# A change to a kernel

A Trainium2 kernel in Tile. Each change is traced through the code before it is run; then its result is given, and at the end why.

## The inputs

From the reference program:

~~~python
D_MODEL = 1024
BATCH = 1
SEQ = 1024
DEPTH = 2
GRID_W = 64
CTX_LEN = 256
N_EVEN = (DEPTH + 1) // 2
N_ODD = DEPTH // 2
NORM_EPS = 1e-6
A_HEADS = 12
A_KV_HEADS = 4
A_HEAD_DIM = 64
A_GROUP = A_HEADS // A_KV_HEADS
A_Q_W = A_HEADS * A_HEAD_DIM
A_KV_W = A_KV_HEADS * A_HEAD_DIM
ROPE_THETA = 10000.0
Q_BLOCK = 128
B_DIM = 512
B_CONV_WIDTH = 31
EVEN_IN = A_Q_W + 2 * A_KV_W + 2 * B_DIM
EVEN_MIX = A_Q_W + B_DIM
C_DIM = 512
C_ORDER = 2
C_SHORT = 3
C_EMB = 33
C_FILTER_HIDDEN = 64
C_FAST_DECAY = 0.3
C_SLOW_DECAY = 1.5
C_DECAY_TARGET = 1e-2
C_IN = (C_ORDER + 1) * C_DIM
D_HEADS = 4
D_KEY_DIM = 128
D_VAL_DIM = 128
D_FORGET = D_HEADS * D_KEY_DIM
D_DIM = D_HEADS * D_VAL_DIM
D_CHUNK = 32
D_IN = 3 * D_FORGET + 2 * D_DIM
ODD_IN = C_IN + D_IN
ODD_MIX = C_DIM + D_DIM
D_FF = 2816
FFN_CONV_WIDTH = 3
kernel_name = 'hybrid_dit_gqa_conformer_hyena_hgrn2'
~~~

The reference program's inputs, by name, type and shape:

~~~text
x: float32 [1, 1024, 1024]
c: float32 [1, 1024]
ctx: float32 [1, 256, 1024]
c_ctx: float32 [1024]
ada_w: float32 [2, 1024, 6144]
ada_b: float32 [2, 6144]
norm1_g: float32 [2, 1024]
norm2_g: float32 [2, 1024]
final_g: float32 [1024]
ev_w_in: float32 [1, 1024, 2304]
ev_q_gain: float32 [1, 64]
ev_k_gain: float32 [1, 64]
ev_conv_w: float32 [1, 31, 512]
ev_conv_b: float32 [1, 512]
ev_ln_g: float32 [1, 512]
ev_ln_b: float32 [1, 512]
ev_w_out: float32 [1, 1280, 1024]
od_w_in: float32 [1, 1024, 4096]
od_short_w: float32 [1, 3, 1536]
od_short_b: float32 [1, 1536]
od_filt_w1: float32 [1, 33, 64]
od_filt_b1: float32 [1, 64]
od_filt_w2: float32 [1, 64, 64]
od_filt_b2: float32 [1, 64]
od_filt_w3: float32 [1, 64, 2048]
od_filt_freq: float32 [1, 64]
od_hyena_skip: float32 [1, 2, 512]
od_lower_bound: float32 [2, 2, 512]
od_gnorm_g: float32 [1, 128]
od_w_out: float32 [1, 1024, 1024]
ffn_w_up: float32 [2, 1024, 5632]
ffn_conv_w: float32 [2, 3, 5632]
ffn_conv_b: float32 [2, 5632]
ffn_w_down: float32 [2, 2816, 1024]
~~~

## The kernel

This version passes the check below. Parts that the changes do not touch are left out, as marked.

~~~python
import math
from contextlib import ExitStack, contextmanager
import numpy as np
import concourse.bass as bass
import concourse.tile as tile
from concourse import mybir
from concourse.masks import make_identity
F32 = mybir.dt.float32
F32R = mybir.dt.float32r
AF = mybir.ActivationFunctionType
ALU = mybir.AluOpType
AX = mybir.AxisListType
PSUM = bass.MemoryType.PSUM
P = 128
D = 1024
KD = D // P
TC = 256
TL = 1024
T = TC + TL
# ... lines 20 to 25 left out
GAP = 15
UL = TC + GAP + TL
# ... lines 28 to 31 left out
        self.parts, self.at, self.n = [], {}, 0
    def add(self, name, a):
        a = np.asarray(a)
        assert a.shape[0] == P
        a = a.reshape(P, -1)
        self.at[name] = (self.n, a.shape[1])
        self.parts.append(a)
        self.n += a.shape[1]
# ... lines 40 to 55 left out
def constants():
# ... lines 57 to 105 left out
    st = np.zeros(T + 8, f32)
    st[0::32] = 1.0
    a["reset"] = np.ascontiguousarray(np.broadcast_to(st, (P, T + 8)))
    return a
def layout(i):
# ... lines 111 to 113 left out
    a["adaw"] = np.ascontiguousarray(
# ... lines 115 to 178 left out
class Side:
    def __init__(self):
        self.gens, self.owed = [], 0.0
    def add(self, g):
        self.gens.append(g)
    def run(self, us):
        self.owed += us
        while self.gens and self.owed > 0:
            try:
                self.owed -= next(self.gens[0])
            except StopIteration:
                self.gens.pop(0)
        if not self.gens:
            self.owed = 0.0
    def drain(self):
        self.run(1e9)
# ... lines 195 to 201 left out
class Kern:
    def __init__(self, tc, ctx, ins, at):
        self.tc, self.nc, self.ctx, self.i, self.at = tc, tc.nc, ctx, ins, at
        self.dbg = {}
    def pool(self, name, bufs=1, space=None, stack=None, side=None):
# ... lines 207 to 214 left out
    def setup(self):
# ... lines 216 to 221 left out
        self.st = self.pool("st", bufs=2)
# ... lines 223 to 240 left out
    def psum(self, name, nL, nb, ns=0):
# ... lines 242 to 245 left out
        if ns:
            self.s_ps()
# ... lines 248 to 250 left out
    def b_ps(self, name="bp", dt=F32):
        return self.ps.tile([P, 512], dt, name=name, tag="b", bufs=self.nb)
    def s_ps(self, name="sp"):
        return self.ps.tile([P, 512], F32, name=name, tag="s", bufs=self.ns)
    def a_ps(self, name="ap"):
        return self.ps.tile([P, 512], F32, name=name, tag="a", bufs=1)
    @contextmanager
    def later(self, n):
        p = self.tc.cur_priority
        self.tc.cur_priority = p + n
        yield
        self.tc.cur_priority = p
    def wunit(self, src, cols=1024):
        nc = self.nc
        raw = self.wp.tile([P, self.wu], F32, name="wraw", tag="wraw", bufs=self.nraw)
        hi = self.wp.tile([P, self.wu], F32R, name="whi", tag="whi", bufs=self.nw)
        lo = self.wp.tile([P, self.wu], F32R, name="wlo", tag="wlo", bufs=self.nw)
        nc.sync.dma_start(out=raw[:, :cols], in_=src)
        nc.scalar.copy(hi[:, :cols], raw[:, :cols])
        nc.gpsimd.tensor_tensor(out=lo[:, :cols], in0=raw[:, :cols], in1=hi[:, :cols].bitcast(F32),
                                op=ALU.subtract)
        return hi, lo
    def mm3(self, out, lh, ll, rh, rl, first, last):
        mm = self.nc.tensor.matmul
        mm(out, lhsT=lh, rhs=rh, start=first, stop=False)
        mm(out, lhsT=lh, rhs=rl, start=False, stop=False)
        mm(out, lhsT=ll, rhs=rh, start=False, stop=last)
    def silu_c(self):
        nc = self.nc
        self.sc = self.cst.tile([P, KD, 32], F32, name="sc")
        nc.vector.memset(self.sc, 0.0)
        nc.scalar.activation(self.sc[:, :, 0:2], self.col("cT", KD, 2), AF.Silu)
    def ada_set(self, l, s, buf, psf, N=1024, js=(0, 1, 2, 3)):
        for _ in self.ada_gen(l, s, buf, psf, N, js):
            pass
    def ada_gen(self, l, s, buf, psf, N, js=(0, 1, 2, 3)):
        nc = self.nc
        ps = psf("adaps")
        for k in range(KD):
            for a in range(0, 2048, N):
                if a // 512 not in js:
                    continue
                w = buf()[:, :N]
                nc.sync.dma_start(out=w, in_=self.i["adaw"][l, s, k, a // 1024][:, a % 1024:a % 1024 + N])
                for b in range(0, N, 512):
                    i = js.index((a + b) // 512)
                    nc.tensor.matmul(ps[32 * i:32 * i + 32, :], lhsT=self.sc[:, k, :],
                                     rhs=w[:, b:b + 512], start=(k == 0), stop=(k == KD - 1),
                                     tile_position=(0, 32 * i))
            yield 1.0
        R = 32 * len(js)
        sb = self.st.tile([P, 512], F32, name="adasb", tag="row", bufs=1)
        nc.scalar.copy(sb[:R], ps[:R])
        pt = psf("adapt")
        for b in range(4):
            nc.tensor.transpose(pt[:, b * R:(b + 1) * R], sb[:R, b * P:(b + 1) * P], self.ident[:R, :R])
        src = pt[:, :4 * R].rearrange("p (b j c) -> p j b c", b=4, c=32)[:, :, :, 0:2]
        bias = self.col(f"adab{l}", 48, 2)[:, s * 16:(s + 1) * 16, :].rearrange("p (j b) c -> p j b c", j=4)
# ... lines 309 to 318 stand in the diff
                nc.sync.dma_start(out=w, in_=self.i["adaw"][l, s, k, j // 2][:, j % 2 * 512:j % 2 * 512 + 512])
                for i, c in enumerate(cs):
                    f = self.sc[:, k, c:c + 1]
                    if k == 0 or pool:
                        t = pool() if k else a[i]
                        (nc.gpsimd if pool else nc.vector).tensor_scalar(out=t, in0=w, scalar1=f, scalar2=None, op0=ALU.mult)
                        if k:
                            self.add(a[i], a[i], t, pool=True)
                    else:
                        self.stt(a[i], w, f, a[i])
                yield 0.7 * len(cs)
            ps = psf("adv")
            n = len(cs)
            for b in range(4):
                for i in range(n):
                    nc.tensor.matmul(ps[:, b * n + i:b * n + i + 1], lhsT=a[i][:, b * P:(b + 1) * P],
                                     rhs=self.ones[:, 0:1], start=True, stop=True)
            m = slice(s * 16 + 4 * j, s * 16 + 4 * j + 4)
            self.add(self.modT[l][:, m, cs[0]:cs[-1] + 1], ps[:, :4 * n].rearrange("p (b c) -> p b c", c=n),
                     bias[:, m, cs[0]:cs[-1] + 1])
    def ada_A(self, l, j, ks=slice(0, KD), cs=(0, 1)):
        nc = self.nc
        m = self.modT[l][:, (1 + 3 * j) * KD:(2 + 3 * j) * KD, :]
        g = self.col(f"n{j + 1}g{l}")
        for c in cs:
            nc.vector.scalar_tensor_tensor(out=self.A[l][j][:, ks, c], in0=m[:, ks, c], scalar=1.0, in1=g[:, ks],
                                           op0=ALU.add, op1=ALU.mult)
    def mod(self, l, j, k, c):
        return self.modT[l][:, j * KD + k, c:c + 1]
    def rsqrt(self, ms, n):
        r = self.st.tile([P, n], F32, name="rs_r", bufs=10)
        self.nc.gpsimd.tensor_tensor(out=r, in0=ms, in1=self.mhalf[:, :n], op=ALU.pow)
        return r
    def ss_add(self, acc, x, k, N, scratch=None, last=False):
        sq = acc
        if k:
            sq = (scratch("sq") if scratch else self.st.tile([P, 512], F32, name="sq", tag="sq", bufs=3))[:, :N]
        self.nc.scalar.activation(sq, x, AF.Square)
        if k and not last:
            self.add(acc, acc, sq, pool=True)
        return sq
    def ss_finish(self, parts, N, count, psf=None, pb=None):
        nc = self.nc
        psf = psf or self.b_ps
        n = N // P
        sums = psf("sums")
        for j in range(n):
            for i, p in enumerate(parts):
                nc.tensor.matmul(sums[:, j:j + 1], lhsT=p[:, j * P:(j + 1) * P], rhs=self.ones[:, 0:1],
                                 start=(i == 0), stop=(i == len(parts) - 1))
        ms = self.st.tile([P, 4], F32, name="ms")
        nc.vector.tensor_scalar(out=ms[:, :n], in0=sums[:, :n], scalar1=1.0 / count, scalar2=EPS,
                                op0=ALU.mult, op1=ALU.add)
        r = self.rsqrt(ms[:, :n], n)
        pb = psf("rsb") if pb is None else pb
        for j in range(n):
            nc.tensor.transpose(pb[:, j * P:(j + 1) * P], r[:, j:j + 1].to_broadcast([P, P]), self.ident)
        return pb
    def rs_rows(self, chunks, N, count, psf=None, pb=None, scratch=None):
        acc = (scratch("acc") if scratch else self.st.tile([P, 512], F32, name="sq", tag="sq", bufs=3))[:, :N]
        for k, x in enumerate(chunks):
            sq = self.ss_add(acc, x, k, N, scratch, k == len(chunks) - 1)
        return self.ss_finish((acc, sq), N, count, psf, pb)
    TT = ((0, TC, 0), (TC, 512, 1), (TC + 512, 512, 1))
    TTL = ((0, 512, 1), (512, 512, 1))
    def norm_h(self, l, j, x, hh, hl, tts, pbs, fp=None, ks=range(KD)):
        nc = self.nc
        for (o, N, lat), pb in zip(tts, pbs):
            cc = 1 - lat
            for k in ks:
                if not fp:
                    t = self.st.tile([P, 512], F32, name="nt", tag="sq", bufs=3)[:, :N]
                else:
                    if k % 2 == 0:
                        tt = fp.tile([P, hh[0].shape[1]], F32, name="nt", tag="fc", bufs=2)
                    t = tt[:, k % 2 * 512:k % 2 * 512 + N]
                h, lo = hh[k][:, o:o + N], hl[k][:, o:o + N]
                nc.vector.scalar_tensor_tensor(out=t, in0=x[k][:, o:o + N], scalar=self.A[l][j][:, k, cc:cc + 1],
                                               in1=pb[:, :N], op0=ALU.mult, op1=ALU.mult)
                b = self.mod(l, 3 * j, k, cc)
                if k % 2:
                    nc.scalar.activation(t, t, AF.Identity, bias=b)
                    nc.scalar.copy(h, t)
                    self.add(lo, t, h.bitcast(F32), ALU.subtract, pool=True)
                else:
# ... lines 404 to 410 stand in the diff
        tiles = list(enumerate(tts))
        cuts = (0,) + tuple(c % len(tts) for c in cuts) + (len(tts),)
        for group in (tiles[a:b] for a, b in zip(cuts, cuts[1:])):
            ss = [accs(n)[:, :t[1][1]] for n, t in enumerate(group)]
            for m in range(KD):
                wk = weights(m)
                if len(group) == 1 and self.ns and m % 2:
                    ps = self.b_ps("pj")
                elif group[0][1][1] < 512 and len(group) == 1:
                    ps = self.s_ps("pj")
                else:
                    ps = self.lat_ps("pj")
                for n, (i, (o, N, lat)) in enumerate(group):
                    out = ps[:, 512 * n:512 * n + N]
                    for k in range(K):
                        lh, ll = wk(k)
                        self.mm3(out, lh, ll, hs[k][0][:, o:o + N], hs[k][1][:, o:o + N], k == 0, k == K - 1)
# ... lines 428 to 433 stand in the diff
                    pb = self.s_ps("rsb")
                pb = self.ss_finish((ss[n], sq[n]), N, D, pb=pb)
                if not self.ns:
                    r = self.wp.tile([P, 512], F32, name="rsr", tag="rsr", bufs=2)
                    self.nc.scalar.copy(r[:, :N], pb[:, :N])
                    pb = r
                pbs.append(pb)
        return pbs
    def split(self, hi, lo, src, dve=False):
        (self.nc.vector.tensor_copy if dve else self.nc.scalar.copy)(hi, src)
        self.nc.vector.tensor_tensor(out=lo, in0=src, in1=hi.bitcast(F32), op=ALU.subtract)
    def dense(self, wk, h, which=(0, 1)):
        lo = h[0][0].shape[1] - TL
        pc = self.b_ps("dc") if 0 in which else None
        pl = self.lat_ps("dl") if 1 in which else None
        K = len(h)
        if pc is not None:
            for k in range(K):
                lh, ll = wk(k)
                self.mm3(pc[:, :TC], lh, ll, h[k][0][:, :TC], h[k][1][:, :TC], k == 0, k == K - 1)
        if pl is not None:
            for n in range(2):
                o = lo + 512 * n
                for k in range(K):
                    lh, ll = wk(k)
                    self.mm3(pl[:, 512 * n:512 * n + 512], lh, ll, h[k][0][:, o:o + 512],
                             h[k][1][:, o:o + 512], k == 0, k == K - 1)
        return pc, pl
    def layer0(self):
        nc = self.nc
        self.nw, self.nraw, self.nb, self.nL = 3, 2, 2, 2
        keep = ExitStack()
        with ExitStack() as sa:
            hpool = self.pool("hA", stack=sa)
            ha = [[hpool.tile([P, TC + 512], F32R, name=f"h{m}{k}") for k in range(KD)] for m in "hl"]
            self.wp = self.pool("wpA", stack=sa)
            with ExitStack() as sx:
                xp = self.pool("xA", stack=sx, side="right")
                with ExitStack() as s0:
                    tp = self.pool("tA", stack=s0)
                    x = [xp.tile([P, T], F32, name=f"x{k}") for k in range(KD)]
                    def half(n):
                        self.ada_set(0, 0, lambda: tp.tile([P, 512], F32, name="adaw", tag="adaw", bufs=26), self.b_ps,
                                     512, (n, 2 + n))
                        self.ada_A(0, 0, slice(4 * n, 4 * n + 4))
                    acc = sq = tp.tile([P, T], F32, name="acc")
                    for k in range(KD):
                        nc.sync.dma_start(out=x[k], in_=self.i["xT"][k])
                        if k:
                            sq = tp.tile([P, T], F32, name="sq", tag="sq", bufs=2)
                        nc.scalar.activation(sq, x[k], AF.Square)
                        if k:
                            self.add(acc, acc, sq)
                    lat = self.lat_ps("rsl")
                    pbs = [None, lat[:, :512], lat[:, 512:]]
                    pbs = [self.ss_finish([acc[:, o:o + N]], N, D, pb=pb)
                           for pb, (o, N, _) in zip(pbs, self.TT)]
                    half(0)
                    ready = [self.glu(0, 1), self.glu(0, 0)]
                    half(1)
                hpool = self.pool("hB", stack=sa)
                adp = self.pool("adA", stack=sa)
                self.qkg, self.rgc, self.rgs = (adp.tile([P] + sh, F32, name=n) for n, sh in
                                                (("qkg", [2, 32, 2]), ("rgc", [8, 2, 32, 2]), ("rgs", [8, 2, 32, 2])))
                hb = [[hpool.tile([P, 512], F32R, name=f"h{m}{k}") for k in range(KD)] for m in "hl"]
                hh, hl = ([Two(*p) for p in zip(ha[i], hb[i])] for i in range(2))
                for n in range(2):
                    self.norm_h(0, 0, x, hh, hl, self.TT, pbs, ks=range(4 * n, 4 * n + 4))
            if "h0" in self.dbg:
                for k in range(KD):
                    nc.sync.dma_start(out=self.dbg["h0"][k], in_=hh[k].parts[0].bitcast(F32))
            h = list(zip(hh, hl))
            c2 = self.pool("cvB", stack=keep, side="right")
            c1 = self.pool("cvA", stack=sa, side="right")
            self.rope_tables(c1)
            conv = [None] * 4
# ... lines 510 to 516 stand in the diff
                if c is not None:
# ... lines 518 to 524 stand in the diff
                    nc.sync.dma_start(out=self.dbg["z"][b, i], in_=zs[b][i])
        self.pss.close()
        self.oc = ExitStack()
        with ExitStack() as sb:
            early = self.attention_all(zs, sb, conv, c2, side, keep)
        self.ws = ExitStack()
        self.wp = self.pool("wp", stack=self.ws)
        self.psum("ps0", 2, 2, 2)
        self.nraw = 2
        for nm, c0, n in (("att", 0, 6), ("cy", 6, 4)):
            if nm in self.dbg:
                for c in range(n):
                    nc.sync.dma_start(out=self.dbg[nm][c], in_=self.od[c0 + c])
        self.xs = ExitStack()
        xp = self.pool("xp", stack=self.xs)
        with ExitStack() as sc:
            oh = self.pool("oh", stack=sc)
            order = (6, 7, 8, 9, 0, 1, 2, 3, 4, 5)
            x = [xp.tile([P, T], F32, name=f"x{k}") for k in range(KD)]
            def unit(m):
                return self.wunit(self.i["wo0"][m].rearrange("p k c -> p (k c)"))
            def unit_tail(m):
# ... lines 547 to 552 stand in the diff
            def weights(m):
                nonlocal tail
                if ready:
                    w = ready.pop()
                else:
                    if m % 4 == 0:
                        tail = unit_tail(m)
                    w = unit(m)
                tl = tail
                def wk(i):
                    k = order[i]
                    if k < 8:
                        return tuple(t[:, k * P:(k + 1) * P] for t in w)
                    a = ((m % 4) * 2 + k - 8) * P
                    return tuple(t[:, a:a + P] for t in tl)
# ... lines 568 to 580 stand in the diff
    def l0_conv(self, c, h, c1, c2, side, ready):
        nc = self.nc
        wg = ready.pop(0) if ready else self.glu(c, 1)
        pg = self.dense(lambda k: tuple(t[:, k * P:(k + 1) * P] for t in wg), h)
        u = (c1 if c < 2 else c2).tile([P, UL], F32, name="u", tag="u", bufs=2)
        uc, ul = u[:, :TC], u[:, TC + GAP:]
        nc.vector.memset(u[:, TC:TC + GAP], 0.0)
        nc.scalar.activation(uc, pg[0][:, :TC], AF.Sigmoid)
        nc.scalar.activation(ul, pg[1], AF.Sigmoid)
        side.run(self.RC)
        wa = ready.pop(0) if ready else self.glu(c, 0)
        pa = self.dense(lambda k: tuple(t[:, k * P:(k + 1) * P] for t in wa), h)
        nc.vector.tensor_tensor(out=uc, in0=pa[0][:, :TC], in1=uc, op=ALU.mult)
        nc.vector.tensor_tensor(out=ul, in0=pa[1], in1=ul, op=ALU.mult)
        side.run(self.RC)
        if c in self.DEFER:
            return u
        acc = c2.tile([P, UL], F32, name=f"conv{c}")
        side.add(self.conv_taps(c, u, acc, c2))
        return acc
    def conv_taps(self, c, u, acc, pool):
        nc = self.nc
        w = self.col("cw", 4, CW)
        nc.vector.tensor_scalar(out=acc, in0=u, scalar1=w[:, c, 15:16], scalar2=self.col("cb")[:, c:c + 1],
                                op0=ALU.mult, op1=ALU.add)
        taps = [j for j in range(CW) if j != 15]
        n = self.PTAPS[c]
        pt = taps[::len(taps) // n][:n] if n else []
        if n:
            acc2 = pool.tile([P, UL], F32, name="acc2", tag="acc2", bufs=1)
            nc.gpsimd.memset(acc2, 0.0)
        for j in pt + [j for j in taps if j not in pt]:
            s = j - 15
            a, b = max(0, -s), min(UL, UL - s)
            if j in pt:
                t = pool.tile([P, UL], F32, name="ctap", tag="ctap", bufs=3)
                nc.scalar.activation(t[:, a:b], u[:, a + s:b + s], AF.Copy, scale=w[:, c, j:j + 1])
                nc.gpsimd.dma_start(out=acc2[:, a:b], in_=t[:, a:b], accum_op=ALU.add)
            else:
                for o in range(a, b, self.VCUT):
                    e = min(b, o + self.VCUT)
                    self.stt(acc[:, o:e], u[:, o + s:e + s], w[:, c, j:j + 1], acc[:, o:e])
            yield 0.3 if j in pt else 1.45
        if n:
            self.add(acc, acc, acc2)
        if "conv" in self.dbg:
            nc.sync.dma_start(out=self.dbg["conv"][c], in_=acc)
    def rope_tables(self, pool):
        nc = self.nc
        g = self.qkg
        nc.sync.dma_start(out=g.rearrange("p a d e -> p (a d e)"), in_=self.i["qkg"])
        nc.vector.tensor_scalar(out=g[:, 0], in0=g[:, 0], scalar1=0.125, scalar2=None, op0=ALU.mult)
        cs, sn = (pool.tile([P, 8, 32], F32, name=n, tag="z", bufs=8) for n in ("rcos", "rsin"))
        nc.sync.dma_start(out=cs, in_=self.i["rcos"])
        nc.sync.dma_start(out=sn, in_=self.i["rsin"])
        for i in range(2):
            for e in range(2):
                self.add(self.rgc[:, :, i, :, e], cs, g[:, i, :, e].unsqueeze(1).to_broadcast([P, 8, 32]), ALU.mult)
# ... lines 639 to 641 left out
    def l0_block(self, blk, h, pool, side):
# ... lines 643 to 645 left out
        for i in range(2):
            d = self.dr.tile([P, 5, 256], F32, name=f"zd{blk}{i}")
            out.append(d)
            for jj in range(5):
# ... lines 650 to 661 left out
                side.run(self.RV if blk == 4 else self.RB)
# ... lines 663 to 667 left out
                ms = self.st.tile([P, 4], F32, name="qkms", bufs=10)
# ... lines 669 to 676 left out
                if j < 2:
                    for hs, a, n in qk:
                        self.add(zr[:, hs], zr[:, hs], self.qkg[:, a].unsqueeze(1).to_broadcast([P, n, 32, 2]), ALU.mult)
                else:
                    t0 = pool.tile([P, 4, 32, 2], F32, name="rt0", tag="rt0", bufs=2)
                    for hs, a, n in qk:
                        sn, cs = (t[:, j - 2, a].unsqueeze(1).to_broadcast([P, n, 32, 2]) for t in (self.rgs, self.rgc))
                        self.add(t0[:, hs], zr[:, hs, :, ::-1], sn, ALU.mult)
                        self.add(zr[:, hs], zr[:, hs], cs, ALU.mult)
# ... lines 686 to 690 left out
    def load_split(self, pool, srcs, n, cut, bufs=4):
        out = []
        a = 0
        for b in cut:
            for k, src in enumerate(srcs):
# ... lines 696 to 698 left out
                y = pool.tile([P, cut[0]], F32, name="ysrc", tag="ysrc", bufs=bufs)[:, :b - a]
# ... lines 700 to 707 left out
    def ysrc(self, pool):
        return pool.tile([P, TC + 512], F32, name="ysrc", tag="ysrc", bufs=2)
    def load_early(self, pool, chunks):
        for src, (hi, lo) in chunks:
            for a, b in ((0, TC + 512), (TC + 512, T)):
                y = self.ysrc(pool)[:, :b - a]
# ... lines 714 to 719 left out
    def l0_ln(self, conv, pool):
        nc = self.nc
        def scratch(name):
            return pool.tile([P, UL], F32, name=name, tag="ctap", bufs=3)[:, :512]
        def psf(name):
            return self.pa.tile([P, 512], F32, name=name, tag="pt", bufs=self.npt)
        for (o, N, lat) in self.TT:
            oc = o + GAP * lat
            mu = psf("mu")
# ... lines 729 to 734 left out
            pb = self.rs_rows([conv[c][:, oc:oc + N] for c in range(4)], N, 512, psf, scratch=scratch)
            yield 2.0
            for c in range(4):
                t = scratch("nt")
# ... lines 739 to 752 left out
    def attention_all(self, zs, sb, conv, pool, side, keep):
# ... lines 754 to 764 left out
        more = Side()
# ... lines 766 to 768 left out
        at, n = 0.0, 0
# ... lines 770 to 790 left out
        for c in self.DEFER:
            u = conv[c]
            conv[c] = ab.tile([P, UL], F32, name=f"conv{c}")
# ... lines 794 to 798 left out
        for _, _, g, gen in steps:
            if g == seen:
                seen += 1
                if g % 2 == 0:
                    side.drain()
# ... lines 804 to 807 left out
                if g in (3, 5, 7):
                    if early is None:
                        more.drain()
                        keep.close()
                        oc = self.pool("ocs", stack=self.oc, side="right")
                        self.ysrc(oc)
# ... lines 814 to 818 left out
            side.run(self.SIDE)
            more.run(self.MORE)
        more.drain()
        while self.late:
            self.late.pop(0)()
# ... lines 824 to 831 left out
    def stack_gen(self, g, zs, gr):
# ... lines 833 to 846 left out
        for (j0, n) in ((0, 2), (2, 4), (6, 4)):
# ... lines 848 to 859 left out
            cs = slice(j0 * P, (j0 + n) * P)
            for s in range(5):
# ... lines 862 to 865 left out
                nc.scalar.copy(q[:, s, cs] if s < 3 else k1[:, cs] if s == 3 else k2[:, cs], pt[:, :n * P])
# ... lines 867 to 872 left out
        at = ((0, TL), (T + TC, T))
# ... lines 874 to 896 left out
    def value_steps(self, u, state):
# ... lines 898 to 905 left out
        for b in range(nb):
# ... lines 907 to 915 left out
            pl = self.st.tile([P, 512], F32R, name="pl", tag="sq", bufs=3)
# ... lines 917 to 940 left out
            if len(self.late) > self.DELAY:
                self.late.pop(0)()
            yield
    npr, DELAY = 4, 2
    def ffn(self, l, x, h, which=(0, 1), side=None):
        nc = self.nc
        def up(f):
            cs = []
            for vg in range(2):
# ... lines 950 to 952 left out
                c = self.fp.tile([P, W], F32, name="fc", tag="fc", bufs=2)
# ... lines 954 to 964 left out
                cs.append(c)
            v, g = cs
            nc.scalar.activation(g, g, AF.Silu)
            nc.vector.tensor_tensor(out=v, in0=v, in1=g, op=ALU.mult)
            gh, gl = ((self.gp or self.fp).tile([P, v.shape[1]], F32R, name="gs", tag="gs", bufs=4) for _ in range(2))
# ... lines 970 to 976 left out
        def up_last(f):
# ... lines 978 to 988 left out
            def ends(vg, out, ps):
                N = out.shape[1]
# ... lines 991 to 993 left out
            g = self.fp.tile([P, W], F32, name="fc", tag="fc", bufs=2)
# ... lines 995 to 1003 left out
            gs = [(self.gp or self.fp).tile([P, W], F32R, name="gs", tag="gs", bufs=4) for _ in range(2)]
            if 0 in which:
                v = self.fp.tile([P, W], F32, name="fc", tag="fc", bufs=2)[:, :o]
# ... lines 1007 to 1015 left out
            vs = [self.st.tile([P, 512], F32, name="fv", tag="sq", bufs=3)[:, :H] for _ in range(2)]
# ... lines 1017 to 1026 left out
        for f in range(NF):
            fs.append((up_last if f == NF - 1 else up)(f))
            if side:
                side.run(8.5)
# ... lines 1031 to 1033 left out
        if side:
            side.drain()
        return self.project(lambda m: lambda k: tuple(t[:, m * P:(m + 1) * P] for t in w[k]), fs[NF - 2:], x, l, 5,
                            self.TT if 0 in which else self.TTL,
                            lambda n: self.fp.tile([P, 512], F32, name="ssacc", tag=("tot", "w3h")[n]),
                            cuts=range(1, len(which) + 1))
    def add(self, out, a, b, op=ALU.add, pool=False):
        (self.nc.gpsimd if pool else self.nc.vector).tensor_tensor(out=out, in0=a, in1=b, op=op)
# ... lines 1042 to 1045 left out
    def radix_fwd(self, x, pool, n2=3, n4=3, nab=2, pmp=False):
        N = x.shape[-1]
# ... lines 1048 to 1088 left out
    def radix_inv(self, Y, pool, n2=3, n4=3, t2="r2", t4="r4"):
        N = Y.shape[-1]
# ... lines 1091 to 1103 left out
        al, be, bg = tmp(2), tmp(2), tmp(2)
# ... lines 1105 to 1150 left out
    def filters(self, fp):
        nc = self.nc
        CN = 256
        self.sdd = [[self.dr.tile([P, 8, 512], F32, name=f"sdd{o}{i}") for i in range(2)] for o in range(2)]
        self.invd = self.dr.tile([P, 2, 512], F32, name="invd")
        def tmp(name, p=P, dt=F32):
            return self.st.tile([p, 512], dt, name=name, tag="sq", bufs=3)
        hd = self.dr.tile([P, TL], F32, name="hd")
        w12 = fp.tile([64, 128], F32, name="w12", tag="fhs", bufs=2)
# ... lines 1160 to 1162 left out
        c2 = float(np.float32(2 * math.pi - 6.28125))
        c3 = float(2 * math.pi - 6.28125 - c2)
        pi = float(np.nextafter(np.float32(math.pi), np.float32(0)))
        for n in range(2):
# ... lines 1167 to 1169 left out
            for li in range(2):
                ps = self.s_ps("fps")
# ... lines 1172 to 1178 left out
                for cc in (c1, c2, c3):
# ... lines 1180 to 1183 left out
            hs = tmp("fhs", P, F32R)
            nc.scalar.copy(hs[0:64], arg)
            nc.vector.tensor_tensor(out=hs[64:128], in0=arg, in1=hs[0:64].bitcast(F32), op=ALU.subtract)
            nc.sync.dma_start(out=hd[:, c], in_=hs.bitcast(F32))
            yield 2.0
        for o in range(2):
            for hf in range(2):
                cs = slice(hf * CN, hf * CN + CN)
                wraw = tmp("w3r").rearrange("p (a b) -> p a b", a=2)
                nc.sync.dma_start(out=wraw, in_=self.i["fw3"][:, o * 1024:(o + 1) * 1024]
                                  .rearrange("p (a b) -> p a b", a=2)[:, :, cs])
                w3h, w3l = (fp.tile([P, 2, CN], F32R, name=m, tag=m) for m in ("w3h", "w3l"))
                nc.scalar.copy(w3h, wraw)
                nc.gpsimd.tensor_tensor(out=w3l, in0=wraw, in1=w3h.bitcast(F32), op=ALU.subtract)
                tot = fp.tile([P, 512], F32, name="tot", tag="tot")
                for j in range(8):
                    dec = fp.tile([P, CN], F32, name="dec", tag="dec", bufs=2)
                    nc.sync.dma_start(out=dec, in_=self.i["decay"][:, j, cs])
                    hst = fp.tile([P, P], F32R, name="hst", tag="fhs", bufs=2)
                    nc.gpsimd.dma_start(out=hst, in_=hd[:, j * P:(j + 1) * P])
                    ps = self.s_ps("hps")
                    for i, w in enumerate((w3h, w3l)):
# ... lines 1206 to 1210 left out
                    if j == 0:
                        nc.vector.memset(fb[0:1, 1, :], 0.0)
                        nc.scalar.activation(tot, flat, AF.Abs)
                    else:
                        ab = tmp("abs")
                        nc.scalar.activation(ab, flat, AF.Abs)
                        self.add(tot, tot, ab, pool=True)
                    sd = tmp("fsd").rearrange("p (a b) -> p a b", a=2)
                    for im, op in enumerate((ALU.add, ALU.subtract)):
                        self.add(sd[:, im], fb[:, 0], fb[:, 1], op)
                        nc.sync.dma_start(out=self.sdd[o][im][:, j, cs], in_=sd[:, im])
                    yield 1.8
                l1b = self.s_ps("l1b")
                nc.tensor.matmul(l1b, lhsT=self.ones, rhs=tot, start=True, stop=True)
                inv = fp.tile([P, CN], F32, name="inv", tag="dec", bufs=2)
# ... lines 1226 to 1228 left out
                nc.sync.dma_start(out=self.invd[:, o, cs], in_=inv)
                yield 2.5
    def spectra(self, sp):
        nc = self.nc
        CN = 256
        self.spd = [[self.dr.tile([17, P, CN], F32, name=f"spd{o}{h}") for h in range(2)] for o in range(2)]
        for o in range(2):
            for hf in range(2):
                cs = slice(hf * CN, hf * CN + CN)
                skb = sp.tile([P, CN], F32, name="skb", tag="skb", bufs=2)
                nc.sync.dma_start(out=skb, in_=self.i["skipb"][o][:, cs])
                inv = sp.tile([P, CN], F32, name="inv", tag="inv", bufs=2)
                nc.sync.dma_start(out=inv, in_=self.invd[:, o, cs])
                for im in range(2):
                    x = sp.tile([P, 8, CN], F32, name="sdx", tag="sdx", bufs=2)
                    nc.sync.dma_start(out=x, in_=self.sdd[o][im][:, :, cs])
                    for u, t in self.radix_fwd(x, sp, 2, 1, 2):
# ... lines 1246 to 1254 left out
                        ps = self.s_ps("sps")
# ... lines 1256 to 1265 left out
    def l1_setup(self):
# ... lines 1267 to 1275 left out
        t = self.lbt = self.st.tile([P, 6, 8], F32, name="lbt", bufs=1)
# ... lines 1277 to 1287 left out
    def l1_values(self, h, sg, side):
        nc = self.nc
        for n in range(4):
            ws = [self.wunit(self.i["w1t"][n, hf].rearrange("p k m -> p (k m)")) for hf in range(2)]
            cs = slice((n % 2) * 256, (n % 2) * 256 + 256)
            for j in range(0 if n < 2 else 2, NT):
# ... lines 1294 to 1299 left out
                if n < 2:
                    nc.scalar.copy(s, ps[:, :256])
                    nc.sync.dma_start(out=self.id_[:, j, cs], in_=s)
                else:
                    nc.scalar.activation(s, ps[:, :256], AF.Silu)
                    nc.sync.dma_start(out=self.gd[:, j - 2, cs], in_=s)
                side.run(2.6)
# ... lines 1307 to 1328 left out
    def l1_project_qf(self, h, sg, side):
        nc = self.nc
        t = self.lbt
        for c in range(4):
# ... lines 1333 to 1336 left out
            side.run(9.5)
            for d in range(2):
# ... lines 1339 to 1346 left out
                side.run(12.0)
    def f_ps(self, name, bufs=1):
        return self.psf.tile([P, 512], F32, name=name, tag=name, bufs=bufs)
    def h_ps(self, name, bufs=1):
        return self.psh.tile([P, 512], F32, name=name, tag=name, bufs=bufs)
    def fft_conv(self, o, hf, x, fp):
        nc = self.nc
        CN = 256
        inv = self.radix_inv(x, fp, 3, 3, "i2", "i4")
        next(inv)
        for u, t in self.radix_fwd(x, fp, 3, 1, 3, True):
            df, di = (fp.tile([P, 4, P], F32, name=n, tag=n, bufs=3) for n in ("df", "di"))
            nc.sync.dma_start(out=df, in_=self.i["dft1"][u])
            nc.sync.dma_start(out=di, in_=self.i["dft2"][u])
            S = fp.tile([P, 3, CN], F32, name="spc", tag="spc", bufs=2)
# ... lines 1362 to 1368 left out
            y = fp.tile([P, 2, CN], F32, name="yy", tag="yy", bufs=2)
            w = fp.tile([P, 2, CN], F32, name="yw", tag="yw", bufs=2)
# ... lines 1371 to 1380 left out
            B = fp.tile([P, 2, CN], F32, name="bs", tag="bs", bufs=4)
            nc.scalar.copy(B, Bp)
            inv.send((u, B))
    def hyena_half(self, hf, fp, st):
        nc = self.nc
        CN = 256
        cs = slice(hf * CN, hf * CN + CN)
        if st == 0:
            z = self.z1[hf] = fp.tile([P, 8, CN], F32, name="xin", tag="xin", bufs=2)
            nc.sync.dma_start(out=z, in_=self.vd[0][:, :, cs])
        z = self.z1[hf]
        self.fft_conv(st, hf, z, fp)
        if st == 0:
            for j in range(8):
                x1 = fp.tile([P, CN], F32, name="x1", tag="x1", bufs=2)
                nc.sync.dma_start(out=x1, in_=self.vd[1][:, j, cs])
                self.add(z[:, j], z[:, j], x1, ALU.mult, pool=True)
            return
        for c in range(2):
            ch = 2 * hf + c
            x2 = fp.tile([P, TL], F32, name="x2", tag="x2", bufs=2)
# ... lines 1402 to 1437 left out
    def hgrn_out(self, h, hp, oacc):
        nc = self.nc
        ec = slice(h * P, (h + 1) * P)
        sq = hp.tile([P, 8, P], F32, name="osq", tag="hg", bufs=1)
        nc.scalar.activation(sq, oacc, AF.Square)
        ms = self.st.tile([P, 8], F32, name="oms")
        nc.vector.tensor_reduce(out=ms, in_=sq, op=ALU.add, axis=AX.X)
        gs = hp.tile([P, 8, P], F32, name="gs", tag="hg", bufs=1)
        nc.sync.dma_start(out=gs, in_=self.gd[:, :, ec])
        self.add(gs, gs, self.gn.unsqueeze(1).to_broadcast([P, 8, P]), ALU.mult, pool=True)
        nc.vector.tensor_scalar(out=ms, in0=ms, scalar1=1.0 / P, scalar2=EPS, op0=ALU.mult, op1=ALU.add)
        r = self.rsqrt(ms, 8)
        self.add(oacc, oacc, r.unsqueeze(2).to_broadcast([P, 8, P]), ALU.mult, pool=True)
        self.add(oacc, oacc, gs, ALU.mult, pool=True)
# ... lines 1452 to 1458 left out
    def hgrn_dir(self, h, d, hp, q, v, oacc):
# ... lines 1460 to 1482 left out
        D = self.st.tile([P, 5, NT], F32, name="hD")
# ... lines 1484 to 1491 left out
        self.add(E, E, q, ALU.mult, pool=True)
# ... lines 1493 to 1556 left out
    def layer1(self, x, pbs):
# ... lines 1558 to 1562 left out
        with ExitStack() as s1:
            h1 = self.pool("h1", stack=s1, side="right")
            hl_ = [[h1.tile([P, TL], F32R, name=f"hl{i}{k}") for k in range(KD)] for i in range(2)]
            with ExitStack() as sa:
                h1c = self.pool("h1c", stack=sa, side="right")
                hc_ = [[h1c.tile([P, TC], F32R, name=f"hc{i}{k}") for k in range(KD)] for i in range(2)]
                hs = [[Two(c, l) for c, l in zip(hc_[i], hl_[i])] for i in range(2)]
                self.norm_h(1, 0, x, hs[0], hs[1], self.TT, pbs, self.fp)
# ... lines 1571 to 1574 left out
                side = Side()
                side.add(self.spectra(sp))
                hs = list(zip(*hs))
                self.l1_setup()
                self.l1_project_qf(hs, sg, side)
                self.l1_values(hs, sg, side)
                side.drain()
# ... lines 1582 to 1602 left out
        fp = self.pool("fft", stack=sf, side="right")
        self.psf = self.pool("ps2", space=PSUM, stack=sf, side="right")
        self.z1 = [None, None]
        for n in range(4):
            self.hyena_half(n % 2, fp, n // 2)
# ... lines 1608 to 1616 left out
        self.wp = self.pool("wp1", stack=self.ws)
        with ExitStack() as s3:
# ... lines 1619 to 1622 left out
            hs = self.load_split(yp, self.yd[:4], TL, (512, TL))
            def weights(m):
                w = ready.pop(0) if ready else unit(m)
                return lambda k: tuple(t[:, k * P:(k + 1) * P] for t in w)
            pbs = self.project(weights, hs, x, 1, 2, self.TTL,
                               lambda n: yp.tile([P, 512], F32, name="ssacc", tag="ssacc", bufs=2),
                               lambda n: yp.tile([P, 512], F32, name=n, tag="ssq", bufs=3))
        return x, pbs
    def wo1(self, m, half):
        return self.i["wo1"][m].rearrange("p k c -> p (k c)")[:, 512 * half:512 * half + 512]
    def l1_out_hgrn(self):
        nc = self.nc
        xs = self.pool("xq")
        with ExitStack() as s:
            self.ps = self.pool("psd", space=PSUM, stack=s)
            self.nw, self.nraw, self.nL, self.wu = 2, 2, 2, 512
            self.wp = self.pool("wpd", stack=s)
            yp = self.pool("ypd", stack=s)
            hs = self.load_split(yp, self.yd[4:], TL, (512, TL), 2)
            x = []
            for m in range(KD):
                xm = xs.tile([P, TL], F32, name=f"x{m}")
                nc.sync.dma_start(out=xm, in_=self.xd[m])
                x.append(xm)
                wh, wl = self.wunit(self.wo1(m, 1), 512)
                ps = self.lat_ps("pj")
                for o in (0, 512):
                    for k in range(4):
                        c = slice(k * P, k * P + P)
                        self.mm3(ps[:, o:o + 512], wh[:, c], wl[:, c], hs[k][0][:, o:o + 512], hs[k][1][:, o:o + 512],
                                 k == 0, k == 3)
                    t = yp.tile([P, 512], F32, name="pa", tag="pa", bufs=2)
                    nc.scalar.activation(t, ps[:, o:o + 512], AF.Identity, scale=self.mod(1, 2, m, 0))
                    self.add(xm[:, o:o + 512], xm[:, o:o + 512], t, pool=True)
        self.wu = 1024
        return x
    wu = 1024
    gp = None
    def final(self, x, out, pbs):
        nc = self.nc
        fp = self.pool("fin")
        for (o, N, _), pb in zip(self.TTL, pbs):
            for k in range(KD):
                t = fp.tile([P, 512], F32, name="ft", tag="ft", bufs=4)
                nc.vector.scalar_tensor_tensor(out=t, in0=x[k][:, o:o + N], scalar=self.col("fing")[:, k:k + 1],
                                               in1=pb, op0=ALU.mult, op1=ALU.mult)
                nc.sync.dma_start(out=out[k][:, o:o + N], in_=t)
def build(tc, ctx, ins, out, at, dbg=None, upto=None):
    k = Kern(tc, ctx, ins, at)
    k.dbg = dbg or {}
    k.setup()
    nc = tc.nc
    k.silu_c()
    x, pbs = k.layer0()
    if "xm" in k.dbg:
        for m in range(KD):
            nc.sync.dma_start(out=k.dbg["xm"][m], in_=x[m])
    if upto == "mix0":
        k.xs.close()
        k.ws.close()
        return
    k.ada_A(0, 1)
    with ExitStack() as s:
        hh, hl = zip(*k.two_parts(KD, "h", s))
        k.fs = ExitStack()
# ... lines 1688 to 1693 stand in the diff
                               lambda i: k.fp.tile([P, 512], F32, name="adacc", tag=("tot", "w3h")[i]), k.s_ps))
        side.add(k.filters(k.fp))
        pbs = k.ffn(0, x, list(zip(hh, hl)), side=side)
    if "x0" in k.dbg:
        for m in range(KD):
            nc.sync.dma_start(out=k.dbg["x0"][m], in_=x[m])
    if upto == "l0":
        k.fs.close()
        k.xs.close()
        k.ws.close()
        return
    x, pbs = k.layer1(x, pbs)
    if "x1m" in k.dbg:
        for m in range(KD):
            nc.sync.dma_start(out=k.dbg["x1m"][m], in_=x[m])
    if upto == "mix1":
        return
    k.ada_A(1, 1, cs=(0,))
    with ExitStack() as s:
        hp = k.pool("h3", stack=s, side="right")
        hh = [hp.tile([P, TL], F32R, name=f"hh{i}") for i in range(KD)]
        hl = [hp.tile([P, TL], F32R, name=f"hl{i}") for i in range(KD)]
        k.norm_h(1, 1, x, hh, hl, k.TTL, pbs)
        k.ws.close()
        k.wp = k.pool("wpF", stack=s, side="right")
        k.gp = k.pool("gp", stack=s, side="right")
        k.fp = k.pool("fp1", stack=s)
        pbs = k.ffn(1, x, list(zip(hh, hl)), (1,))
    k.final(x, out, pbs)
_OUT = ((KD, P, TL), "float32")
def kernel(**inputs):
    import concourse.bacc as bacc
    from concourse.bass_utils import run_bass_kernel_spmd
    arrays, at = layout(inputs)
    nc = bacc.Bacc("TRN2", target_bir_lowering=False, num_devices=1)
    feed, ins = {}, {}
    for name, a in arrays.items():
        feed["in_" + name] = a
        ins[name] = nc.dram_tensor("in_" + name, a.shape, mybir.dt.from_np(a.dtype), kind="ExternalInput").ap()
    out = nc.dram_tensor("out_dram", _OUT[0], F32, kind="ExternalOutput").ap()
    with tile.TileContext(nc, schedule_with_timeline_sim=True) as tc, ExitStack() as ctx:
        build(tc, ctx, ins, out, at)
    r = run_bass_kernel_spmd(nc, [feed], core_ids=[0])
    y = r.results[0]["out_dram"]
    return np.ascontiguousarray(y.reshape(D, TL).T).reshape(1, TL, D)
~~~

## The check

Each version is built for the chip and then run in the instruction-level simulator with its race detector on. The run must end, and the outputs must be finite and agree with the reference within bounds. A version can fail by a data race, a semaphore race, a deadlock, NaN or inf, wrong values, a read of memory that it has not written, or a refusal by the build. The simulator fills memory that was never written with NaN and refuses most reads of bytes that still belong to an earlier tile. Tile gives a tile its slot at its first write; tiles of one tag take their slots in the order in which the code first writes them, while other ready work may be reordered; a deadlock over slots is found when the kernel is built. The race detector takes semaphore waits and drains, with what follows from them, as order. Queue order serves between TensorE's matmuls and transposes, except in the row-tile case below; on another engine it does not order a compute instruction's write after an earlier compute instruction's read, whatever the distance. It also counts as data races, when nothing orders them, two engines on one PSUM bank and 32-partition quadrant, reads included; two matmuls from different row tiles of one tiling mode into one bank and quadrant; and two Pool instructions in which different Q7 cores both read or both write the same 16 partitions, the cores being counted from each operand's start partition. A wait on an engine's compute instruction covers its earlier compute instructions. Most reads of SBUF or PSUM bytes last written under another tensor's name are refused, padding included.

## Change 1, to the kernel above

~~~diff
--- before.py
+++ after.py
@@ -309,10 +309,10 @@
         dst = self.modT[l][:, s * 16:(s + 1) * 16, :].rearrange("p (j b) c -> p j b c", j=4)
         for i, j in enumerate(js):
             nc.vector.tensor_tensor(out=dst[:, j], in0=src[:, i], in1=bias[:, j], op=ALU.add)
-    def ada_vec(self, l, s, cs, wbuf, acc, psf, pool=None):
+    def ada_vec(self, l, s, cs, wbuf, acc, psf, pool=None, js=(0, 1, 2, 3)):
         nc = self.nc
         bias = self.col(f"adab{l}", 48, 2)
-        for j in range(4):
+        for j in js:
             a = [acc(i) for i in range(len(cs))]
             for k in range(KD):
                 w = wbuf()
@@ -404,7 +404,7 @@
                     nc.scalar.activation(h, t, AF.Identity, bias=b)
                     nc.vector.scalar_tensor_tensor(out=lo, in0=t, scalar=b, in1=h.bitcast(F32),
                                                    op0=ALU.add, op1=ALU.subtract)
-    def project(self, weights, hs, x, l, j, tts, accs, scratch=None, cuts=(-1,)):
+    def project(self, weights, hs, x, l, j, tts, accs, scratch=None, cuts=(-1,), side=None):
         K = len(hs)
         pbs = []
         sq = [None, None]
@@ -428,6 +428,8 @@
                     xt = x[m][:, o:o + N]
                     self.stt(xt, out, self.mod(l, j, m, 1 - lat), xt)
                     sq[n] = self.ss_add(ss[n], xt, m, N, scratch, m == KD - 1)
+                if side:
+                    side.run(self.OSIDE if m < KD - 1 else 1e9)
             for n, (i, (o, N, lat)) in enumerate(group):
                 pb = None
                 if self.ns and i < 2:
@@ -510,7 +512,7 @@
             side = Side()
             self.od = [self.dr.tile([P, T], F32, name=f"od{c}") for c in range(10)]
             zs = [None] * 5
-            ada = [(0, 1), (0, 2)]
+            ada = [(0, 1)]
             for blk, c in ((None, 0), (None, 1), (None, 2), (4, 3), (0, None), (1, None), (2, None), (3, None)):
                 if blk is not None:
                     zs[blk] = self.l0_block(blk, h, c1, side)
@@ -518,7 +520,8 @@
                     conv[c] = self.l0_conv(c, h, c1, c2, side, ready)
                 if ada and (blk, c) in self.ADA:
                     with self.later(400):
-                        self.ada_set(*ada.pop(0), lambda: c2.tile([P, UL], F32, name="adaw", tag="ctap", bufs=3), self.a_ps)
+                        self.ada_set(*ada.pop(0), lambda: c2.tile([P, UL], F32, name="adaw", tag="ctap", bufs=3), self.a_ps,
+                                     js=(0, 1))
         if "z" in self.dbg:
             for b in range(5):
                 for i in range(2):
@@ -547,6 +550,12 @@
                 return self.wunit(self.i["wo0t"][m // 4].rearrange("p m k c -> p (m k c)"))
             tail = unit_tail(0)
             ready = [unit(0)]
+            side = Side()
+            for s, js in ((1, (2, 3)), (2, (0, 1))):
+                side.add(self.ada_vec(0, s, (0, 1),
+                                      lambda: self.st.tile([P, 512], F32, name="adaw", tag="sq", bufs=3),
+                                      lambda i: oh.tile([P, 512], F32, name="adacc", tag="ysrc", bufs=2),
+                                      self.s_ps, js=js))
             hs = early + self.load_split(oh, [self.od[k] for k in order[7:]], T, (512, TC + 512, T), 2)
             for k in range(KD):
                 nc.sync.dma_start(out=x[k], in_=self.i["xT"][k])
@@ -568,13 +577,14 @@
                 return wk
             pbs = self.project(weights, hs, x, 0, 2, self.TT,
                                lambda n: oh.tile([P, 512], F32, name="ssacc", tag="ssacc", bufs=2),
-                               lambda n: oh.tile([P, 512], F32, name=n, tag="ssq", bufs=2))
+                               lambda n: oh.tile([P, 512], F32, name=n, tag="ssq", bufs=2), side=side)
         self.oc.close()
         return x, pbs
+    OSIDE = 6.4
     PTAPS = (8, 8, 0, 0)
     VCUT = 1300
     DEFER = ()
-    ADA = ((None, 0), (None, 1))
+    ADA = ((None, 0),)
     RB, RV, RC = 0.75, 2.0, 12.0
     def glu(self, c, g):
         return self.wunit(self.i["wglu"][c, g].rearrange("p k m -> p (k m)"))
@@ -1688,6 +1698,9 @@
         k.fp = k.pool("fp", stack=k.fs)
         k.norm_h(0, 1, x, hh, hl, k.TT, pbs)
         side = Side()
+        bufs = (lambda: k.st.tile([P, 512], F32, name="adaw", tag="sq", bufs=3),
+                lambda i: k.fp.tile([P, 512], F32, name="adacc", tag=("tot", "w3h")[i]), k.s_ps)
+        side.add(k.ada_vec(0, 2, (0, 1), *bufs, js=(2, 3)))
         for n in range(3):
             side.add(k.ada_vec(1, n, (0,) if n else (0, 1),
                                lambda: k.st.tile([P, 512], F32, name="adaw", tag="sq", bufs=3),
~~~

### Trace

1. The diff, hunk by hunk.
- `ada_vec` gains `js`; its loop runs `for j in js`.
- `project` gains `side=None`.
- `project` calls `side.run(self.OSIDE if m < KD - 1 else 1e9)` after each m.
- `ada` shrinks to `[(0, 1)]`: set s=2 leaves the early phase.
- The early `ada_set(0, 1, ...)` gets `js=(0, 1)`, default N=1024, tag `ctap`, bank `a_ps`.
- layer0 adds two `ada_vec` generators, (s=1, j 2,3) and (s=2, j 0,1); weights in `st` tag `sq` (bufs 3), accumulators in `oh` tag `ysrc` (bufs 2), PSUM `s_ps`.
- The layer0 `project` receives `side`.
- `OSIDE = 6.4`; `ADA` has one entry.
- build adds `ada_vec(0, 2, (0, 1), js=(2, 3))` to the ffn side, tags `sq`, `tot`, `w3h`.

2. Which `modT[0]` rows does each piece write? Set s, part j writes rows `s * 16 + 4 * j` to +4. `mod(l, j, k)` reads row `j * KD + k`.
- Set 0: rows 0-15, unchanged.
- Early s=1, j 0,1: rows 16-23, which is mod j=2.
- Side s=1, j 2,3: rows 24-31, mod j=3.
- Side s=2, j 0,1: rows 32-39, mod j=4.
- ffn side s=2, j 2,3: rows 40-47, mod j=5.
All 48 rows are written, both columns: `ada_set` writes both, and in the `ada_vec` pieces cs is (0, 1).

3. Does each read follow its write in code order? The layer0 `project(weights, hs, x, 0, 2, ...)` reads rows 16-23, written in the early phase. `k.ada_A(0, 1)` reads `(1 + 3) * 8 = 32` to 40; `norm_h(0, 1, ...)` reads `self.mod(l, 3 * j, ...)`, rows 24-31. Both come after layer0 returns, and `side.run(1e9)` at m=7 of the first group has exhausted both generators by then. Rows 40-47 are read by `self.project(..., x, l, 5, ...)` in `ffn`, after `side.drain()`. Lines 970 to 976 and 1031 to 1033 are left out and may hold partial down projections that use the gate; this needs the timing of step 4.

4. Timing of the new ffn generator. It stands first in `side`. Each k yields `0.7 * 2 = 1.4`; a j costs 11.2. After f=0 `side.run(8.5)` takes 7 steps (9.8), owed -1.3. After f=1 owed is 7.2: k=7 of j=2, then the resume that finishes rows 40-43 and does k=0 of j=3, up to k=4; owed -1.2. After f=2 owed 7.3: k=5,6,7, then the finish of rows 44-47. So rows 40-47 exist only after f=2. Whether a read of mod j=5 stands inside the loop before that is decided by lines 1031 to 1033, which are left out. The final `project` covers only `fs[NF - 2:]` with `w[k]`, so the earlier f chunks are consumed somewhere in those lines. The printed code shows no earlier read; the point stays open.

5. Early `ada_set` with `js=(0, 1)`, N=1024. a=0: `0 // 512 = 0` is in js; b=0 gives i=0, b=512 gives `js.index(1) = 1`. a=1024: 2 is not in js, skipped. R=64. `sb[:64]` copies `ps[:64]`, both quadrants written. Transposes fill `pt[:, 0:256]`; `src` has j = 256/(4·32) = 2 entries, matching the two of `enumerate(js)`. `ps` and `pt` share tag `a` with one slot; `ps` is last read by the copy before `pt` is written. The two groups sit in quadrants 0 and 1 of one bank; the Trainium skill, "PSUM — Partial Sum Buffer", states that groups in different quadrants of a bank are independent. This place is sound.

6. Tag `ysrc` in `oh`. `load_split(oh, ..., (512, TC + 512, T), 2)` makes `y` of `[P, 512]`, tag `ysrc`, bufs 2, the same shape and count as `adacc`. All `y` tiles are written in code before `project` starts, the accumulators afterwards. Each `y` is a staging source that `load_split` splits into hi and lo, in lines left out; its release does not depend on anything the side work produces. Per j exactly two accumulators are live, filling both slots. They are released by the `adv` matmuls of that j, which need their own chain and a slot of tag `s` (step 8). The next j takes both slots afterwards. No SBUF growth arises, and no cycle.

7. Tag `sq` in `st`, three slots. Each `w` is written by DMA and read by two Vector instructions in the same step, before the yield. In the layer0 `project` the scratch is `ssq` in `oh`, and `ss_finish` uses `ms` and `rs_r`, so no `sq` tile is held across a `side.run`. At k=0 `t = a[i]` is written whole by `tensor_scalar`; later `self.stt(a[i], w, f, a[i])` accumulates in place. Every byte read is first written under its own name.

8. PSUM tag `s`, `self.psum("ps0", 2, 2, 2)`, two slots. `cuts=(-1,)` gives cuts (0, 2, 3): group one holds tiles 0 and 1, group two tile 2. In group one `len(group) == 2`, so `pj` comes from `lat_ps`. The side takes four `adv` tiles from `s`, each read by its `self.add` at once. Trips: m=0 owed 6.4, 5 steps; m=1 owed 5.8, 5 steps, first `adv`; the rest follow, with 44.8 in total, and m=7 drains. Only then come `pb = self.s_ps("rsb")` for i=0 and i=1, which hold both slots until `norm_h`. Does a side tile need `s` after that? In group two `self.gens` is empty, so `run` does nothing. Tile 2 has N=512, so `pj` is `lat_ps` or `b_ps`. The `1e9` at m=7 closes the suspicion of a slot deadlock.

9. The `adv` matmuls: n=2, columns 0-7, each `start=True, stop=True`, nothing accumulates, so clearing bits harms no sum. `ps[:, :8]` rearranged is [P,4,2], matching `modT[:, m, 0:2]` and `bias`. The add runs on Vector with one PSUM input; Tile orders it after the matmuls on that bank. `pool` is None, so GpSimd touches no PSUM.

10. Do the side writes to `modT[0]` conflict with the gate reads? Rows 24-39 are written while rows 16-23 are read, on Vector, disjoint bytes, and Tile tracks the tile's accesses.

11. ffn side slots. `tot` and `w3h` in `k.fp` take one accumulator each per j, released at that j's matmuls, then used in order by the three layer-1 sets, `filters`, and `ssacc` after the drain. `adv` needs tag `s` after `norm_h` has read the two `rsb` tiles, which precedes it in code and needs only rows 24-39. An accumulator pair stays live across `up(f)`, which uses `fc` and `gs`. The shift of 22.4 units moves where `filters` pauses; at its yields the printed lines hold `w12`, `tot`, `w3h`, `w3l`, not `sq` tiles, except in unseen lines 1167 to 1183. `up_last` takes two `sq` tiles, leaving one.

12. Removed work: one `ada_set` with its `ctap` and `a_ps` uses, and half of the loads of the other. Its dependencies were on its own tiles, and readers of rows 24-47 now depend on the new writers.

13. Weighing. No fault shows in the printed lines. The riskiest new accesses are the side's `s_ps` tiles beside the held `rsb` tiles, closed by `side.run(... else 1e9)`, and the gate rows 40-47, closed in print by `side.drain()` before the last `project`. A gate read in lines 1031 to 1033 before the side work of f=2 has run would be a read of unwritten memory, but the printed lines do not show one. The version should pass.

Verdict before the run: it passes the check (chance of passing: 66 in 100).

### Result

The version passed the check. It also gave the right result on a Trainium2 chip.

## Why change 1 passed

A near version deadlocked:

~~~text
DeadlockException: Deadlock detected!
Tile adacc_10357 (needed by I-10361, InstTensorScalarPtr from kernel.py::324) is waiting for a slot of tag 'ysrc' of pool 'oh' (bufs=2); all of that tag's slots are held by adacc_10123, adacc_10124.
Tile adaw_10412 (needed by I-10413, InstDMACopy from kernel.py::319) is waiting for a slot of tag 'sq' of pool 'st' (bufs=3); all of that tag's slots are held by adaw_10359, adaw_10363, adaw_10408.
Tile adv_10347 (needed by I-10348, InstMatmult from kernel.py::334) is waiting for a slot of tag 's' of pool 'ps0' (bufs=2); all of that tag's slots are held by rsb_10218, rsb_10230.
[cut]
~~~

From that version to this one:

~~~diff
--- before.py
+++ after.py
@@ -430,5 +430,5 @@
                     sq[n] = self.ss_add(ss[n], xt, m, N, scratch, m == KD - 1)
                 if side:
-                    side.run(self.OSIDE)
+                    side.run(self.OSIDE if m < KD - 1 else 1e9)
             for n, (i, (o, N, lat)) in enumerate(group):
                 pb = None
@@ -579,8 +579,7 @@
                                lambda n: oh.tile([P, 512], F32, name="ssacc", tag="ssacc", bufs=2),
                                lambda n: oh.tile([P, 512], F32, name=n, tag="ssq", bufs=2), side=side)
-            side.drain()
         self.oc.close()
         return x, pbs
-    OSIDE = 3.6
+    OSIDE = 6.4
     PTAPS = (8, 8, 0, 0)
     VCUT = 1300
~~~

The tightest place is PSUM tag `s`, two slots from `self.psum("ps0", 2, 2, 2)`. After the m loop of the first group, `pb = self.s_ps("rsb")` runs for i=0 and i=1, and both tiles stay live until `norm_h(0, 1, ...)` reads them. That `norm_h` needs `modT[0]` rows 24-39, which the side's `adv` tiles produce. The rule comes from the code and Tile's slot order: every `adv` must be written before the two `rsb` tiles. `side.run(self.OSIDE if m < KD - 1 else 1e9)` secures this by emptying the side at m=7 of the first group.

The near version ran `side.run(self.OSIDE)` with `OSIDE = 3.6`. Eight trips grant 28.8 of the 44.8 needed, 21 steps of 1.4. Two `adv` tiles were emitted before the `rsb` pair and two after it. The message shows `adv_10347` waiting on tag `s`, held by `rsb_10218` and `rsb_10230`. Those wait for `norm_h`, which waits for rows 32-39. The other lines follow from this: `adacc_10123` and `adacc_10124` likely hold `ysrc` until that `adv`'s matmuls, so `adacc_10357` gets no slot and the three `adaw` tiles are never read. Whether `OSIDE = 6.4` alone suffices: not run; by the count it would, since seven trips grant 44.8 and the eighth, at m=7, gives the one more resume that the last `adv` needs, still before the `rsb` pair.

The trace in hindsight. Step 8 decided it: it found both `s` slots held by `rsb` until `norm_h` and closed the cycle with the `1e9` at m=7, the line the near version lacked. Step 4 left open a read of rows 40-47 in left-out lines before f=2 ends; the pass shows no such read of unwritten memory. Step 6 rested on left-out lines for the release of `y` in `load_split`, and step 11 on left-out lines of `filters` for `sq` tiles held across a yield; the build found no slot cycle, which settles both.

To carry over. When a side generator that takes tiles of a pool tag is interleaved into a loop, list the tiles of that tag that are held past the loop and what their readers need. If those readers need the generator's output, check that it is drained in code before the held tiles fill the slots.
